# A change to a kernel

A Trainium2 kernel in Tile. Each change is traced through the code before it is run; then its result is given, and at the end why.

## The inputs

From the reference program:

~~~python
D_MODEL = 2048
BATCH = 1
SEQ = 256
DEPTH = 1
DEC_BATCH = 1
DEC_SEQ = 256
PAST_LEN = 128
D_MIX = D_MODEL
W_RG = D_MIX // 2
RG_BLOCKS = 4
RG_BS = W_RG // RG_BLOCKS
RG_C = 8.0
CONV_W = 4
CONV_LEFT = 2
GLA_HEADS = 4
GLA_DV = (D_MIX - W_RG) // GLA_HEADS
GLA_DK = GLA_DV // 2
GK_RANK = 16
GATE_NORM = 16.0
CHUNK = 64
D_FF = 4 * D_MODEL
EPS = 1e-6
QK_W = GLA_HEADS * GLA_DK
V_W = GLA_HEADS * GLA_DV
P_IN = 2 * W_RG + 2 * QK_W + 2 * V_W + 2 * GK_RANK
kernel_name = 'hymba_style_rglru_gla_encoder'
_drawn_inputs = setup_inputs
def setup_inputs(seed: int = 0) -> dict:
    key = jax.random.key(seed)
    ks = jax.random.split(key, 32)
    f32 = jnp.float32
    def nrm(k, shape, scale):
        return scale * jax.random.normal(k, shape, f32)
    def gain(k, n):
        return 1.0 + 0.05 * jax.random.normal(k, (DEPTH, n), f32)
    def lam(k):
        u = jax.random.uniform(k, (DEPTH, W_RG), f32, 0.9, 0.999)
        sg = u ** (1.0 / RG_C)
        return jnp.log(sg) - jnp.log1p(-sg)
    return {
        'x_prompt': jax.random.normal(ks[0], (BATCH, SEQ, D_MODEL), f32),
        'x_sample': jax.random.normal(ks[1], (DEC_BATCH, DEC_SEQ, D_MODEL), f32),
        'norm_mix_pre': gain(ks[2], D_MODEL),
        'w_in': nrm(ks[3], (DEPTH, D_MODEL, P_IN), D_MODEL ** -0.5),
        'rg_conv_w': nrm(ks[4], (DEPTH, CONV_W, W_RG), CONV_W ** -0.5),
        'rg_conv_b': nrm(ks[5], (DEPTH, W_RG), 0.02),
        'rg_a_w_fwd': nrm(ks[6], (DEPTH, RG_BLOCKS, RG_BS, RG_BS), RG_BS ** -0.5),
        'rg_a_b_fwd': nrm(ks[7], (DEPTH, W_RG), 0.02),
        'rg_i_w_fwd': nrm(ks[8], (DEPTH, RG_BLOCKS, RG_BS, RG_BS), RG_BS ** -0.5),
        'rg_i_b_fwd': nrm(ks[9], (DEPTH, W_RG), 0.02),
        'rg_lambda_fwd': lam(ks[10]),
        'rg_a_w_bwd': nrm(ks[11], (DEPTH, RG_BLOCKS, RG_BS, RG_BS), RG_BS ** -0.5),
        'rg_a_b_bwd': nrm(ks[12], (DEPTH, W_RG), 0.02),
        'rg_i_w_bwd': nrm(ks[13], (DEPTH, RG_BLOCKS, RG_BS, RG_BS), RG_BS ** -0.5),
        'rg_i_b_bwd': nrm(ks[14], (DEPTH, W_RG), 0.02),
        'rg_lambda_bwd': lam(ks[15]),
        'gla_gk_w_fwd': nrm(ks[16], (DEPTH, GK_RANK, QK_W), GK_RANK ** -0.5),
        'gla_gk_b_fwd': nrm(ks[17], (DEPTH, QK_W), 0.1),
        'gla_gk_w_bwd': nrm(ks[18], (DEPTH, GK_RANK, QK_W), GK_RANK ** -0.5),
        'gla_gk_b_bwd': nrm(ks[19], (DEPTH, QK_W), 0.1),
        'gla_norm': gain(ks[20], GLA_DV),
        'w_out': nrm(ks[21], (DEPTH, D_MIX, D_MODEL), D_MIX ** -0.5),
        'norm_mix_post': gain(ks[22], D_MODEL),
        'norm_ffn_pre': gain(ks[23], D_MODEL),
        'w_up': nrm(ks[24], (DEPTH, D_MODEL, D_FF), D_MODEL ** -0.5),
        'w_down': nrm(ks[25], (DEPTH, D_FF, D_MODEL), D_FF ** -0.5),
        'norm_ffn_post': gain(ks[26], D_MODEL),
    }
def setup_inputs(seed=0):
    import zlib
    import numpy as np
    out = dict(_drawn_inputs(seed))
    spreads = {}
    factors = {'rg_a_b_fwd': 40.523,
     'rg_i_b_fwd': 23.885,
     'rg_a_b_bwd': 42.371,
     'rg_i_b_bwd': 21.993,
     'gla_gk_b_fwd': 3.536,
     'gla_gk_b_bwd': 3.623}
    for name, (base, spread) in spreads.items():
        noise = np.random.default_rng([zlib.crc32(name.encode()), seed]).standard_normal(out[name].shape)
        drawn = base * np.exp(spread * noise) if base else spread * noise
        out[name] = __import__('jax').numpy.asarray(drawn.astype(out[name].dtype))
    for name, factor in factors.items():
        out[name] = (out[name] * factor).astype(out[name].dtype)
    return out
~~~

## The kernel

This version passes the check below.

~~~python
from collections import deque
from contextlib import ExitStack
import concourse.bass as bass
import concourse.tile as tile
from concourse import mybir
from concourse._compat import with_exitstack
from concourse.masks import make_identity
F32 = mybir.dt.float32
F32R = mybir.dt.float32r
I32 = mybir.dt.int32
AF = mybir.ActivationFunctionType
ALU = mybir.AluOpType
PSUM = bass.MemoryType.PSUM
DRAM = bass.MemoryType.DRAM
P = 128
D = 2048
KD = D // P
TOK = 512
SEQ = 256
NT = TOK // P
H = 4
DK = 128
DV = 256
CH = 64
RANK = 16
FF = 4 * D
NG = 8
GF = FF // P // NG
EPS = 1e-6
VC = 352
C_CONVW = 0
C_CONVB = 32
C_AF, C_IF, C_AB, C_IB = 40, 48, 56, 64
C_LAM = 72
C_GKF, C_GKB = 88, 92
C_GN = 96
NVEC = 98
class Item:
    def __init__(self, src, n, mm, pre=None, post=None):
        self.src, self.n, self.mm, self.pre, self.post = src, n, mm, pre, post
@with_exitstack
def hymba_kernel(ctx: ExitStack, tc: tile.TileContext, x, wz, wv, wg, wo, wu, wd, vec, gkw, nw, out):
    nc = tc.nc
    act, dve, pe, pool = nc.scalar, nc.vector, nc.tensor, nc.gpsimd
    const = ctx.enter_context(tc.tile_pool(name="const", bufs=1))
    ring = ctx.enter_context(tc.tile_pool(name="ring", bufs=3))
    actp = ctx.enter_context(tc.tile_pool(name="actp", bufs=1))
    mrp = ctx.enter_context(tc.tile_pool(name="mrp", bufs=1))
    psp = ctx.enter_context(tc.tile_pool(name="psp", bufs=1, space=PSUM))
    drp = ctx.enter_context(tc.tile_pool(name="drp", bufs=1, space=DRAM))
    ctx.enter_context(tc.manual_schedule())
    def bank(i):
        return psp.tile([P, 512], F32, tag=f"b{i}", name=f"b{i}")
    items = []
    raws, splits = {}, {}
    state = {"dma": 0, "split": 0}
    def issue_dma(upto):
        while state["dma"] <= upto and state["dma"] < len(items):
            i = state["dma"]
            r = ring.tile([P, 1024], F32, tag="raw", name="raw")
            nc.sync.dma_start(out=r[:, :items[i].n], in_=items[i].src)
            raws[i] = r
            state["dma"] += 1
    def issue_split(upto):
        while state["split"] <= upto and state["split"] < len(items):
            i = state["split"]
            n = items[i].n
            r = raws.pop(i)
            hi = ring.tile([P, 1024], F32R, tag="whi", name="whi")
            lo = ring.tile([P, 1024], F32R, tag="wlo", name="wlo")
            act.copy(hi[:, :n], r[:, :n])
            dve.tensor_tensor(out=lo[:, :n], in0=r[:, :n], in1=hi[:, :n].bitcast(F32), op=ALU.subtract)
            splits[i] = (hi, lo)
            state["split"] += 1
    queues = [deque(), deque()]
    def pop():
        for q in queues:
            if q:
                q.popleft()()
    vecs = const.tile([P, NVEC], F32, name="vecs")
    gkw_sb = const.tile([48, 512], F32, name="gkw_sb")
    ident = const.tile([P, P], F32, name="ident")
    ones = const.tile([P, P], F32, name="ones")
    maskf = const.tile([P, P], I32, name="maskf")
    maskb = const.tile([P, P], I32, name="maskb")
    smask = const.tile([P, 520], F32, name="smask")
    nsp = const.tile([P, 32], F32, name="nsp")
    lrT = const.tile([48, TOK], F32, name="lrT")
    stat = const.tile([P, 48], F32, name="stat")
    half = const.tile([P, 1], F32, name="half")
    mr = mrp.tile([P, KD, TOK], F32, tag="mr", name="mr")
    def mr_row(t):
        return mr[:, 4 * t:4 * t + 4, :].rearrange("p a b -> p (a b)")
    for t in range(NT):
        nc.sync.dma_start(out=mr_row(t), in_=x[t * P:(t + 1) * P, :])
    actH = actp.tile([P, KD, TOK], F32R, tag="actH", name="actH")
    actL = actp.tile([P, KD, TOK], F32R, tag="actL", name="actL")
    def table(name):
        if state.get("table") != name:
            act.preload_act_table_set(name)
            state["table"] = name
    def rstd_of(dst, src, n):
        pool.tensor_scalar(out=dst, in0=src, scalar1=1.0 / n, scalar2=EPS, op0=ALU.mult, op1=ALU.add)
        pool.tensor_tensor(out=dst, in0=dst, in1=half, op=ALU.pow)
    def split_T(h, t, j, b):
        ps = bank(b)
        for i in range(4):
            k = 4 * j + i
            pe.transpose(out=ps[:, i * P:(i + 1) * P], in_=h[:, k * P:(k + 1) * P], identity=ident)
        v = ps.rearrange("p (a b) -> p a b", b=P)
        hi = actH[:, 4 * j:4 * j + 4, t * P:(t + 1) * P]
        lo = actL[:, 4 * j:4 * j + 4, t * P:(t + 1) * P]
        act.copy(hi, v)
        dve.tensor_tensor(out=lo, in0=v, in1=hi.bitcast(F32), op=ALU.subtract)
    p1 = {}
    vs = {}
    def triple(ps, a, b, first, last):
        (ah, al), (bh, bl) = a, b
        pe.matmul(ps, lhsT=ah, rhs=bh, start=first, stop=False)
        pe.matmul(ps, lhsT=ah, rhs=bl, start=False, stop=False)
        pe.matmul(ps, lhsT=al, rhs=bh, start=False, stop=last)
    def v_mm(c, kp):
        def mm(hi, lo):
            if kp == 0:
                p1["vps"] = [bank(4 * (c % 2) + t) for t in range(NT)]
            for t in range(NT):
                ps = p1["vps"][t]
                for kk in range(2):
                    k = 2 * kp + kk
                    sl = slice(t * P, (t + 1) * P)
                    triple(ps[:, :VC], (actH[:, k, sl], actL[:, k, sl]),
                           (hi[:, kk * VC:(kk + 1) * VC], lo[:, kk * VC:(kk + 1) * VC]),
                           kp == 0 and kk == 0, kp == 7 and kk == 1)
        return mm
    def v_post(c):
        def post():
            v = p1["v"]
            for t in range(NT):
                ps = p1["vps"][t]
                if c == 0:
                    dve.tensor_copy(p1["lr"][:, t, :], ps[:, 0:48])
                    act.copy(v[:, t, 0:16], ps[:, 16:32])
                    act.copy(v[:, t, 16:VC - 32], ps[:, 48:VC])
                else:
                    o = c * VC - 32
                    (act.copy if t % 2 else dve.tensor_copy)(v[:, t, o:o + VC], ps[:, :VC])
            if c == 0:
                queues[0].append(lambda: None)
                queues[0].append(lr_transpose)
                queues[0].append(lr_evac)
        return post
    def lr_transpose():
        p1["lrps"] = bank(0)
        for t in range(NT):
            pe.transpose(out=p1["lrps"][:48, t * P:(t + 1) * P], in_=p1["lr"][:, t, :], identity=ident)
    def lr_evac():
        act.copy(lrT, p1["lrps"][:48, :])
    for c in range(3):
        for kp in range(8):
            items.append(Item(wv[c, kp], 2 * VC, v_mm(c, kp), None, v_post(c) if kp == 7 else None))
    items[0].pre = lambda: open_p1()
    rot = {"n": 0}
    MAINB = [0, 1, 6, 7]
    def main_bank():
        b = bank(MAINB[rot["n"] % 4])
        rot["n"] += 1
        return b
    def zT_items(f, evac):
        st = {}
        def mk(hf):
            def mm(hi, lo):
                if hf == 0:
                    st["ps"] = main_bank()
                for kk in range(8):
                    k = 8 * hf + kk
                    sl = slice(kk * P, (kk + 1) * P)
                    triple(st["ps"], (hi[:, sl], lo[:, sl]), (actH[:, k, :], actL[:, k, :]), k == 0, k == 15)
            return mm
        items.append(Item(wz[f, 0], 1024, mk(0)))
        items.append(Item(wz[f, 1], 1024, mk(1), None, lambda: evac(st["ps"])))
    def wk(tag, dt=F32, shape=(P, TOK)):
        return p1["pool"].tile(list(shape), dt, tag=tag, name=tag)
    gd = {}
    def q_evac(h):
        def f(ps):
            q = wk("q")
            act.activation(q, ps, AF.Copy, scale=DK ** -0.5)
            gd["q", h] = q
        return f
    def k_evac(h):
        def f(ps):
            k = wk("k")
            dve.tensor_copy(k, ps)
            gd["k", h] = k
            steps = gla_steps(h)
            queues[0].extend(steps)
        return f
    def rev(t, lo, hi):
        return t[:, lo:hi][:, ::-1]
    def gla_steps(h):
        s = {}
        mA = mr[:, 8 + 2 * h, :]
        mB = mr[:, 9 + 2 * h, :]
        hv = slice(h * DV, (h + 1) * DV)
        v = p1["v"]
        def lg(d, b):
            ps = bank(b)
            pe.matmul(ps, lhsT=gkw_sb[32 * d:32 * d + RANK, h * DK:(h + 1) * DK],
                      rhs=lrT[32 * d:32 * d + RANK, :], start=True, stop=True)
            s["lg", d] = ps
        tmp = {}
        def dec_a():
            table("exp_and_others")
            for d in range(2):
                ps = s["lg", d]
                bias = vecs[:, (C_GKF, C_GKB)[d] + h:(C_GKF, C_GKB)[d] + h + 1]
                tmp[d] = (wk("t1"), wk("t2")) if d == 0 else (mA, mB)
                m, e = tmp[d]
                act.activation(e, ps, AF.Abs, bias=bias)
                act.activation(e, e, AF.Exp, scale=-1.0)
                dve.tensor_scalar(out=m, in0=ps, scalar1=bias, scalar2=0.0, op0=ALU.add, op1=ALU.min)
        def dec_b():
            table("natural_log")
            for d in range(2):
                m, e = tmp[d]
                act.activation(e, e, AF.Ln, bias=1.0)
                dve.tensor_tensor(out=m, in0=m, in1=e, op=ALU.subtract)
                if d == 0:
                    dve.tensor_tensor_scan(out=e, data0=smask[:, 0:TOK], data1=m, initial=0.0,
                                           op0=ALU.mult, op1=ALU.add)
                else:
                    dve.tensor_tensor_scan(out=rev(e, 0, TOK), data0=rev(smask, 1, TOK + 1), data1=rev(m, 0, TOK),
                                           initial=0.0, op0=ALU.mult, op1=ALU.add)
                c3 = e.rearrange("p (c i) -> p c i", i=CH)
                last = c3[:, :, CH - 1:CH] if d == 0 else c3[:, :, 0:1]
                dve.tensor_tensor(out=m.rearrange("p (c i) -> p c i", i=CH), in0=last.to_broadcast([P, 8, CH]),
                                  in1=c3, op=ALU.subtract)
        def dec_c():
            table("exp_and_others")
            for d in range(2):
                m, e = tmp[d]
                c3 = e.rearrange("p (c i) -> p c i", i=CH)
                last = c3[:, :, CH - 1:CH] if d == 0 else c3[:, :, 0:1]
                qe, ke, ks = wk(f"qe{d}"), wk(f"ke{d}"), wk(f"ks{d}")
                dec = p1["dec"].tile([P, 8], F32, tag=f"dec{d}", name=f"dec{d}")
                act.activation(qe, e, AF.Exp, scale=1.0 / 16)
                act.activation(ke, e, AF.Exp, scale=-1.0 / 16)
                act.activation(ks, m, AF.Exp, scale=1.0 / 16)
                act.activation(dec, last.rearrange("p a b -> p (a b)"), AF.Exp, scale=1.0 / 16)
                q, k = gd["q", h], gd["k", h]
                dve.tensor_tensor(out=qe, in0=qe, in1=q, op=ALU.mult)
                dve.tensor_tensor(out=ke, in0=ke, in1=k, op=ALU.mult)
                dve.tensor_tensor(out=ks, in0=ks, in1=k, op=ALU.mult)
                s["qe", d], s["ke", d], s["ks", d], s["dec", d] = qe, ke, ks, dec
        def attn(d, b):
            ps = bank(b)
            for t in range(NT):
                sl = slice(t * P, (t + 1) * P)
                pe.matmul(ps[:, sl], lhsT=s["ke", d][:, sl], rhs=s["qe", d][:, sl], start=True, stop=True)
            s["at", d] = ps
        def select(d):
            dst = (mA, mB)[d]
            pool.memset(dst, 0.0)
            m = (maskf, maskb)[d]
            for t in range(NT):
                sl = slice(t * P, (t + 1) * P)
                dve.copy_predicated(out=dst[:, sl], mask=m, data=s["at", d][:, sl])
            if d == 1:
                dve.tensor_tensor(out=mA, in0=mA, in1=mB, op=ALU.add)
        def ksT(d, b):
            ps = bank(b)
            for t in range(NT):
                sl = slice(t * P, (t + 1) * P)
                pe.transpose(out=ps[:, sl], in_=s["ks", d][:, sl], identity=ident)
            s["ktps", d] = ps
        def ksT_evac(d):
            kt = wk(f"ke{d}")
            act.copy(kt, s["ktps", d])
            s["kt", d] = kt
        def kv(d, c, b):
            ps = bank(b)
            r0 = (c % 2) * CH
            for sq in range(2):
                t = 2 * sq + c // 2
                pe.matmul(ps[:, sq * DV:(sq + 1) * DV], lhsT=s["kt", d][r0:r0 + CH, t * P:(t + 1) * P],
                          rhs=v[r0:r0 + CH, t, hv], start=True, stop=True)
            s["kv", d, c] = ps
        order = {0: [0, 1, 2], 1: [3, 2, 1]}
        home = {(0, 0): "ks0", (0, 1): "t1", (0, 2): "t2", (1, 0): "ks1", (1, 1): "t3", (1, 2): None}
        def state_up(d, n):
            c = order[d][n]
            nxt = c + 1 if d == 0 else c - 1
            tg = home[d, n]
            S = mB if tg is None else wk(tg)
            ps = s["kv", d, c]
            if n == 0:
                dve.tensor_copy(S, ps)
            else:
                prev = s["S", d, c]
                for sq in range(2):
                    sl = slice(sq * DV, (sq + 1) * DV)
                    dve.scalar_tensor_tensor(out=S[:, sl], in0=prev[:, sl],
                                             scalar=s["dec", d][:, 4 * sq + c:4 * sq + c + 1],
                                             in1=ps[:, sl], op0=ALU.mult, op1=ALU.add)
            s["S", d, nxt] = S
        def o_intra(m, b):
            ps = bank(b)
            s["o", m] = ps
            vv = slice(h * DV + m * P, h * DV + (m + 1) * P)
            for t in range(NT):
                sl = slice(t * P, (t + 1) * P)
                pe.matmul(ps[:, sl], lhsT=v[:, t, vv], rhs=mA[:, sl], start=(t == 0), stop=False)
        def o_inter(d, m):
            ps = s["o", m]
            cs = (1, 2, 3) if d == 0 else (0, 1, 2)
            for c in cs:
                for sq in range(2):
                    o = sq * DV + m * P
                    sl = slice(sq * SEQ + c * CH, sq * SEQ + (c + 1) * CH)
                    pe.matmul(ps[:, sl], lhsT=s["S", d, c][:, o:o + P], rhs=s["qe", d][:, sl],
                              start=False, stop=(d == 1 and c == cs[-1] and sq == 1))
        def s0():
            lg(0, 3)
            lg(1, 4)
        def s4():
            attn(0, 2)
            attn(1, 3)
            ksT(0, 4)
            ksT(1, 5)
        def s5():
            select(0)
            select(1)
            ksT_evac(0)
            ksT_evac(1)
            kv(0, 0, 2)
            kv(0, 1, 3)
            kv(0, 2, 4)
            kv(1, 3, 5)
        def s6():
            for n in range(3):
                state_up(0, n)
            state_up(1, 0)
            kv(1, 2, 2)
            kv(1, 1, 3)
            for m in range(2):
                o_intra(m, 4 + m)
                o_inter(0, m)
        def s7():
            state_up(1, 1)
            state_up(1, 2)
            for m in range(2):
                o_inter(1, m)
        def s8():
            for m in range(2):
                dst = (mA, mB)[m]
                act.copy(dst, s["o", m])
                sq = wk(f"ke{m}")
                act.activation(sq, s["o", m], AF.Square)
                s["sq", m] = sq
            ps = bank(2)
            for m in range(2):
                pe.matmul(ps, lhsT=ones, rhs=s["sq", m], start=(m == 0), stop=(m == 1))
            s["ss"] = ps
        def s9():
            r = wk("rs")
            table("sqrt_and_others")
            act.activation(r, s["ss"], AF.Sqrt, scale=1.0 / DV, bias=stat[:, 47:48])
            dve.reciprocal(out=r, in_=r)
            for m in range(2):
                dst = (mA, mB)[m]
                dve.scalar_tensor_tensor(out=dst, in0=dst, scalar=vecs[:, C_GN + m:C_GN + m + 1], in1=r,
                                         op0=ALU.mult, op1=ALU.mult)
            gd["done", h] = True
        return [s0, dec_a, dec_b, dec_c, s4, s5, s6, s7, s8, s9]
    rg = {}
    def rx_evac(ft):
        n, m = divmod(ft, 2)
        def f(ps):
            xp = p1["xp"]
            act.copy(xp[:, :, 2:2 + SEQ], ps.rearrange("p (s t) -> p s t", s=2))
            xc = wk(f"xc{m}")
            x3 = xc.rearrange("p (s t) -> p s t", s=2)
            dve.tensor_scalar(out=x3, in0=xp[:, :, 0:SEQ], scalar1=vecs[:, C_CONVW + ft:C_CONVW + ft + 1],
                              scalar2=vecs[:, C_CONVB + ft:C_CONVB + ft + 1], op0=ALU.mult, op1=ALU.add)
            for j in range(1, 4):
                c = C_CONVW + 8 * j + ft
                dve.scalar_tensor_tensor(out=x3, in0=xp[:, :, j:j + SEQ], scalar=vecs[:, c:c + 1], in1=x3,
                                         op0=ALU.mult, op1=ALU.add)
            if m == 0:
                rg["xch"] = wk("xch", F32R, (P, 2, TOK))
                rg["xcl"] = wk("xcl", F32R, (P, 2, TOK))
            act.copy(rg["xch"][:, m, :], xc)
            dve.tensor_tensor(out=rg["xcl"][:, m, :], in0=xc, in1=rg["xch"][:, m, :].bitcast(F32), op=ALU.subtract)
            rg["xc", m] = xc
        return f
    def gate_item(ft):
        n, m = divmod(ft, 2)
        s = {}
        cols = (C_AF, C_IF, C_AB, C_IB)
        def mm(hi, lo):
            for g in range(4):
                ps = main_bank()
                for kt in range(2):
                    sl = slice((2 * g + kt) * P, (2 * g + kt + 1) * P)
                    triple(ps, (hi[:, sl], lo[:, sl]), (rg["xch"][:, kt, :], rg["xcl"][:, kt, :]), kt == 0, kt == 1)
                s["ps", g] = ps
        def post():
            table("sigmoid_and_others")
            for g in range(4):
                o = wk(f"g{g}")
                act.activation(o, s["ps", g], AF.Sigmoid, bias=vecs[:, cols[g] + ft:cols[g] + ft + 1])
                s["g", g] = o
            s["T", 0], s["T", 1] = mr[:, ft, :], wk("T")
            for d in range(2):
                act.activation(s["T", d], s["g", 2 * d], AF.Tanh, scale=nsp[:, 16 + 8 * d + ft:17 + 8 * d + ft])
            queues[1].extend([r1, lambda: r2(0), lambda: r2(1)])
        def r1():
            table("exp_and_others")
            for d in range(2):
                act.activation(s["g", 2 * d], s["g", 2 * d], AF.Exp, scale=nsp[:, 8 * d + ft:8 * d + ft + 1])
            table("sqrt_and_others")
            for d in range(2):
                act.activation(s["T", d], s["T", d], AF.Sqrt)
            xc = rg["xc", m]
            for d in range(2):
                dve.tensor_tensor(out=s["g", 2 * d + 1], in0=s["g", 2 * d + 1], in1=xc, op=ALU.mult)
        def r2(d):
            a, i, T = s["g", 2 * d], s["g", 2 * d + 1], s["T", d]
            dve.scalar_tensor_tensor(out=T, in0=a, scalar=1.0, in1=T, op0=ALU.add, op1=ALU.mult)
            dve.tensor_tensor(out=i, in0=i, in1=T, op=ALU.mult)
            for sq in range(2):
                lo, hi = sq * SEQ, (sq + 1) * SEQ
                w = (lambda t: t[:, lo:hi]) if d == 0 else (lambda t: rev(t, lo, hi))
                dve.tensor_tensor_scan(out=w(T), data0=w(a), data1=w(i), initial=0.0, op0=ALU.mult, op1=ALU.add)
            if d == 1:
                dve.tensor_tensor(out=mr[:, ft, :], in0=s["T", 0], in1=s["T", 1], op=ALU.add)
                rg["done", ft] = True
        items.append(Item(wg[ft], 1024, mm, None, post))
    def g_evac(j):
        def f(ps):
            assert gd.get(("done", j // 2))
            t = wk("q")
            table("sigmoid_and_others")
            act.activation(t, ps, AF.Sigmoid)
            dve.tensor_tensor(out=t, in0=t, in1=ps, op=ALU.mult)
            dve.tensor_tensor(out=mr[:, 8 + j, :], in0=mr[:, 8 + j, :], in1=t, op=ALU.mult)
        return f
    def gate_evac(j):
        def f(ps):
            assert rg.get(("done", j))
            t, u = wk("k"), wk("q")
            table("sigmoid_and_others")
            act.activation(t, ps, AF.Square)
            dve.tensor_scalar(out=t, in0=t, scalar1=0.044715, scalar2=1.0, op0=ALU.mult, op1=ALU.add)
            dve.tensor_tensor(out=t, in0=t, in1=ps, op=ALU.mult)
            act.activation(u, t, AF.Tanh, scale=0.7978845608028654)
            dve.scalar_tensor_tensor(out=u, in0=u, scalar=1.0, in1=ps, op0=ALU.add, op1=ALU.mult)
            dve.scalar_tensor_tensor(out=mr[:, j, :], in0=mr[:, j, :], scalar=0.5, in1=u, op0=ALU.mult, op1=ALU.mult)
        return f
    for n in range(4):
        zT_items(n, q_evac(n))
        if n:
            gate_item(2 * n - 2)
        zT_items(4 + n, k_evac(n))
        if n:
            gate_item(2 * n - 1)
        zT_items(8 + 2 * n, rx_evac(2 * n))
        zT_items(9 + 2 * n, rx_evac(2 * n + 1))
    for j in range(8):
        zT_items(24 + j, g_evac(j))
        if j < 2:
            gate_item(6 + j)
    for j in range(8):
        zT_items(16 + j, gate_evac(j))
    def open_p1():
        st = ExitStack()
        p1["stack"] = st
        p1["pool"] = st.enter_context(tc.tile_pool(name="p1", bufs=1))
        p1["dec"] = st.enter_context(tc.tile_pool(name="decp", bufs=1))
        p1["v"] = wk("v", F32, (P, NT, H * DV))
        p1["lr"] = wk("lr", F32, (P, NT, 48))
        p1["xp"] = wk("xp", F32, (P, 2, SEQ + 3))
        pool.memset(p1["xp"][:, :, 0:2], 0.0)
        pool.memset(p1["xp"][:, :, SEQ + 2:SEQ + 3], 0.0)
    p2 = {}
    KPO = [4, 5, 6, 7, 0, 1, 2, 3]
    def mix_split(kp, s):
        sl = slice(s * 256, (s + 1) * 256)
        ks = slice(2 * kp, 2 * kp + 2)
        act.copy(actH[:, ks, sl], mr[:, ks, sl])
        dve.tensor_tensor(out=actL[:, ks, sl], in0=mr[:, ks, sl], in1=actH[:, ks, sl].bitcast(F32), op=ALU.subtract)
    def open_p2():
        while queues[0] or queues[1]:
            pop()
        p1["stack"].close()
        p2["f"] = ctx.enter_context(tc.tile_pool(name="fp", bufs=1))
        p2["pool"] = ctx.enter_context(tc.tile_pool(name="p2", bufs=2))
        p2["wpost"] = p2["f"].tile([P, D], F32, tag="wpost", name="wpost")
        nc.sync.dma_start(out=p2["wpost"], in_=nw[1:2, :].to_broadcast([P, D]))
    def g2_mm(s, c, j, kp):
        def mm(hi, lo):
            if j == 0:
                b0 = 2 * (c % 2)
                p2["ps"] = [bank(b0), bank(b0 + 1)]
            for i in range(2):
                t = 2 * s + i
                sl = slice(t * P, (t + 1) * P)
                for kk in range(2):
                    k = 2 * kp + kk
                    triple(p2["ps"][i], (actH[:, k, sl], actL[:, k, sl]),
                           (hi[:, kk * 512:(kk + 1) * 512], lo[:, kk * 512:(kk + 1) * 512]),
                           j == 0 and kk == 0, j == 7 and kk == 1)
        return mm
    def g2_pre(s, c, j):
        def pre():
            if s == 0 and c == 0:
                if j == 0:
                    open_p2()
                    mix_split(KPO[0], 0)
                if j < 7:
                    mix_split(KPO[j + 1], 0)
            if s == 0 and c == 1:
                mix_split(KPO[j], 1)
            if c == 0 and j == 0:
                p2["mw"] = [p2["pool"].tile([P, D], F32, tag=f"mw{i}", name=f"mw{i}", bufs=1) for i in range(2)]
            if s == 0 and c == 2 and j == 0:
                nc.sync.dma_start(out=mr_row(0), in_=x[0:P, :])
                nc.sync.dma_start(out=mr_row(1), in_=x[P:2 * P, :])
                nc.sync.dma_start(out=mr_row(3), in_=nw[2:3, :].to_broadcast([P, D]))
        return pre
    def g2_post(s, c):
        def post():
            for i in range(2):
                t = 2 * s + i
                ps = p2["ps"][i]
                sl = slice(c * 512, (c + 1) * 512)
                dve.tensor_tensor(out=p2["mw"][i][:, sl], in0=ps, in1=p2["wpost"][:, sl], op=ALU.mult)
                jk = p2["pool"].tile([P, 512], F32, tag="jk", name="jk")
                act.activation(jk, ps, AF.Square, accum_out=stat[:, 4 + 4 * t + c:5 + 4 * t + c])
                if c == 3:
                    queues[0].extend(tail_steps(t, p2["mw"][i]))
        return post
    x1d = drp.tile([TOK, D], F32, name="x1d")
    def tail_steps(t, mw):
        slot = mr_row(t % 2)
        rs = stat[:, 20 + t:21 + t]
        rs2 = stat[:, 24 + t:25 + t]
        def a():
            dve.tensor_reduce(out=rs, in_=stat[:, 4 + 4 * t:8 + 4 * t], axis=mybir.AxisListType.X, op=ALU.add)
            rstd_of(rs, rs, D)
            dve.scalar_tensor_tensor(out=mw, in0=mw, scalar=rs, in1=slot, op0=ALU.mult, op1=ALU.add)
            act.activation(slot, mw, AF.Square, accum_out=rs2)
            rstd_of(rs2, rs2, D)
        def b():
            nc.scalar.dma_start(out=x1d[t * P:(t + 1) * P, :], in_=mw)
            dve.scalar_tensor_tensor(out=slot, in0=mw, scalar=rs2, in1=mr_row(3), op0=ALU.mult, op1=ALU.mult)
        def c():
            split_T(slot, t, 0, 4)
            split_T(slot, t, 1, 5)
        def d():
            split_T(slot, t, 2, 6)
            split_T(slot, t, 3, 7)
            if t < 2:
                nc.scalar.dma_start(out=slot, in_=x[(t + 2) * P:(t + 3) * P, :])
        return [a, b, c, d]
    for s in range(2):
        for c in range(4):
            for j, kp in enumerate(KPO):
                items.append(Item(wo[c, kp], 1024, g2_mm(s, c, j, kp), g2_pre(s, c, j),
                                  g2_post(s, c) if j == 7 else None))
    def up_items(g, fi, banks, sl):
        st = {}
        w = sl.stop - sl.start
        ft = g * GF + fi
        def mk(hf):
            def mm(hi, lo):
                if g == 0 and fi == 0 and hf == 0 and sl.start == 0:
                    p2["fH"] = p2["f"].tile([P, GF, TOK], F32R, tag="fH", name="fH")
                    p2["fL"] = p2["f"].tile([P, GF, TOK], F32R, tag="fL", name="fL")
                if hf == 0:
                    st["ps"] = bank(banks[fi % len(banks)])
                for kk in range(8):
                    k = 8 * hf + kk
                    ws = slice(kk * P, (kk + 1) * P)
                    triple(st["ps"][:, :w], (hi[:, ws], lo[:, ws]), (actH[:, k, sl], actL[:, k, sl]), k == 0, k == 15)
            return mm
        def post():
            ps = st["ps"][:, :w]
            r = p2["pool"].tile([P, 512], F32, tag="jk", name="jk")
            f = p2["pool"].tile([P, 512], F32, tag="ft", name="ft")
            act.activation(r[:, :w], ps, AF.Relu)
            dve.scalar_tensor_tensor(out=f[:, :w], in0=ps, scalar=0.0, in1=r[:, :w], op0=ALU.max, op1=ALU.mult)
            act.copy(p2["fH"][:, fi, sl], f[:, :w])
            dve.tensor_tensor(out=p2["fL"][:, fi, sl], in0=f[:, :w], in1=p2["fH"][:, fi, sl].bitcast(F32),
                              op=ALU.subtract)
        items.append(Item(wu[ft, 0], 1024, mk(0)))
        items.append(Item(wu[ft, 1], 1024, mk(1), None, post))
    def down_items(g):
        last = g == NG - 1
        for c in range(4):
            st = {}
            for kp in range(4):
                def mm(hi, lo, c=c, kp=kp, st=st):
                    if kp == 0:
                        b0 = 4 if c % 2 == 0 else 0
                        st["ps"] = [bank(b0 + t) for t in range(NT)]
                    for t in range(NT):
                        sl = slice(t * P, (t + 1) * P)
                        for kk in range(2):
                            k = 2 * kp + kk
                            triple(st["ps"][t], (p2["fH"][:, k, sl], p2["fL"][:, k, sl]),
                                   (hi[:, kk * 512:(kk + 1) * 512], lo[:, kk * 512:(kk + 1) * 512]),
                                   k == 0, k == GF - 1)
                def post(c=c, st=st):
                    cs = slice(c * 512, (c + 1) * 512)
                    for t in range(NT):
                        y = p2["y"][:, t, cs]
                        if g == 0:
                            if t % 2:
                                act.copy(y, st["ps"][t])
                            else:
                                dve.tensor_copy(y, st["ps"][t])
                            continue
                        dve.tensor_tensor(out=y, in0=st["ps"][t], in1=y, op=ALU.add)
                        if last:
                            jk = p2["pool"].tile([P, 512], F32, tag="jk", name="jk")
                            act.activation(jk, y, AF.Square, accum_out=stat[:, 4 + 4 * t + c:5 + 4 * t + c])
                            dve.tensor_tensor(out=y, in0=y, in1=p2["wpost2"][:, cs], op=ALU.mult)
                    if last and c == 3:
                        for t in range(NT):
                            final(t)
                def pre(c=c, kp=kp):
                    if g == 0 and c == 0 and kp == 0:
                        while queues[0]:
                            pop()
                        p2["y"] = mrp.tile([P, NT, D], F32, tag="mr", name="y")
                        p2["wpost2"] = p2["f"].tile([P, D], F32, tag="wpost", name="wpost2")
                        nc.sync.dma_start(out=p2["wpost2"], in_=nw[3:4, :].to_broadcast([P, D]))
                    if last and c == 0 and kp == 0:
                        p2["x1"] = actp.tile([P, NT, D], F32, tag="actH", name="x1")
                        for t in range(NT):
                            nc.scalar.dma_start(out=p2["x1"][:, t, :], in_=x1d[t * P:(t + 1) * P, :])
                items.append(Item(wd[g, c, kp], 1024, mm, pre, post if kp == 3 else None))
    def final(t):
        rs = stat[:, 20 + t:21 + t]
        dve.tensor_reduce(out=rs, in_=stat[:, 4 + 4 * t:8 + 4 * t], axis=mybir.AxisListType.X, op=ALU.add)
        rstd_of(rs, rs, D)
        dve.scalar_tensor_tensor(out=p2["x1"][:, t, :], in0=p2["y"][:, t, :], scalar=rs, in1=p2["x1"][:, t, :],
                                 op0=ALU.mult, op1=ALU.add)
        (nc.sync, nc.scalar)[t % 2].dma_start(out=out[t * P:(t + 1) * P, :], in_=p2["x1"][:, t, :])
    for fi in range(GF):
        up_items(0, fi, [0, 1, 2, 3], slice(0, 256))
    for fi in range(GF):
        up_items(0, fi, [4, 5, 6, 7], slice(256, 512))
    for g in range(NG):
        if g:
            for fi in range(GF):
                up_items(g, fi, [4, 5, 6, 7], slice(0, TOK))
        down_items(g)
    make_identity(nc, ident)
    pool.memset(half, -0.5)
    p0s = ExitStack()
    p0 = p0s.enter_context(tc.tile_pool(name="p0", bufs=2))
    wpre = p0.tile([P, D], F32, name="wpre", bufs=1)
    nc.scalar.dma_start(out=wpre, in_=nw[0:1, :].to_broadcast([P, D]))
    nc.scalar.dma_start(out=vecs, in_=vec)
    nc.scalar.dma_start(out=gkw_sb, in_=gkw)
    issue_dma(2)
    for t in range(NT):
        hh = p0.tile([P, D], F32, tag="h", name="h")
        act.activation(hh, mr_row(t), AF.Square, accum_out=stat[:, t:t + 1])
        rstd_of(stat[:, t:t + 1], stat[:, t:t + 1], D)
        dve.scalar_tensor_tensor(out=hh, in0=mr_row(t), scalar=stat[:, t:t + 1], in1=wpre, op0=ALU.mult, op1=ALU.mult)
        for j in range(4):
            split_T(hh, t, j, (4 * t + j) % 8)
    pool.memset(ones, 1.0)
    pool.memset(stat[:, 47:48], EPS)
    pool.memset(smask, 1.0)
    pool.memset(smask[:, 0:512].rearrange("p (c i) -> p c i", i=CH)[:, :, 0:1], 0.0)
    pool.memset(smask[:, 512:513], 0.0)
    mt = p0.tile([P, 2, P], F32, name="mt", bufs=1)
    pool.affine_select(out=mt[:, 0, :], in_=ones, pattern=[[1, P]], compare_op=ALU.is_ge, fill=0.0, base=0,
                       channel_multiplier=-1)
    pool.affine_select(out=mt[:, 1, :], in_=ones, pattern=[[-1, P]], compare_op=ALU.is_ge, fill=0.0, base=0,
                       channel_multiplier=1)
    pool.memset(mt[0:CH, 0, CH:P], 0.0)
    pool.memset(mt[CH:P, 1, 0:CH], 0.0)
    dve.tensor_copy(maskf, mt[:, 0, :])
    dve.tensor_copy(maskb, mt[:, 1, :])
    lam = vecs[:, C_LAM:C_LAM + 16]
    e = p0.tile([P, 6, 16], F32, name="sp", bufs=1)
    table("natural_log_exp_and_others")
    act.activation(e[:, 0], lam, AF.Abs)
    act.activation(e[:, 0], e[:, 0], AF.Exp, scale=-1.0)
    dve.tensor_scalar(out=e[:, 1], in0=e[:, 0], scalar1=2.0, scalar2=None, op0=ALU.add)
    dve.reciprocal(out=e[:, 1], in_=e[:, 1])
    dve.tensor_tensor(out=e[:, 1], in0=e[:, 0], in1=e[:, 1], op=ALU.mult)
    dve.tensor_tensor(out=e[:, 2], in0=e[:, 1], in1=e[:, 1], op=ALU.mult)
    dve.memset(e[:, 3], 2.0 / 17)
    for k in range(15, 0, -2):
        dve.tensor_tensor(out=e[:, 3], in0=e[:, 3], in1=e[:, 2], op=ALU.mult)
        dve.tensor_scalar(out=e[:, 3], in0=e[:, 3], scalar1=2.0 / k, scalar2=None, op0=ALU.add)
    dve.tensor_tensor(out=e[:, 3], in0=e[:, 3], in1=e[:, 1], op=ALU.mult)
    dve.tensor_scalar(out=e[:, 4], in0=lam, scalar1=-1.0, scalar2=0.0, op0=ALU.mult, op1=ALU.max)
    dve.tensor_tensor(out=e[:, 3], in0=e[:, 3], in1=e[:, 4], op=ALU.add)
    dve.tensor_scalar(out=nsp[:, 0:16], in0=e[:, 3], scalar1=-8.0, scalar2=None, op0=ALU.mult)
    dve.tensor_scalar(out=nsp[:, 16:32], in0=e[:, 3], scalar1=4.0, scalar2=None, op0=ALU.mult)
    p0s.close()
    issue_split(2)
    issue_dma(5)
    for i, it in enumerate(items):
        if it.pre:
            it.pre()
        it.mm(*splits.pop(i))
        pop()
        issue_split(i + 3)
        issue_dma(i + 6)
        if it.post:
            it.post()
_INS = ["x", "wz", "wv", "wg", "wo", "wu", "wd", "vec", "gkw", "nw"]
def _pack(inputs):
    import numpy as np
    g = {k: np.asarray(v) for k, v in inputs.items()}
    c = np.ascontiguousarray
    a = {}
    a["x"] = c(np.concatenate([g["x_prompt"].reshape(-1, D), g["x_sample"].reshape(-1, D)], 0))
    w = g["w_in"][0]
    rx, rgt, q, k, v, gg, lrf, lrb = np.split(w, [1024, 2048, 2560, 3072, 4096, 5120, 5136], axis=1)
    z = np.concatenate([q, k, rx, rgt, gg], 1)
    def stat_tiles(m):
        n = m.shape[1] // P
        return c(m.reshape(2, 8, P, n, P).transpose(3, 0, 2, 1, 4).reshape(n, 2, P, 1024))
    a["wz"] = stat_tiles(z)
    vv = np.concatenate([lrf, v[:, :16], lrb, v[:, 16:]], 1)
    a["wv"] = c(vv.reshape(8, 2, P, 3, VC).transpose(3, 0, 2, 1, 4).reshape(3, 8, P, 2 * VC))
    gates = np.stack([g[n][0] for n in ("rg_a_w_fwd", "rg_i_w_fwd", "rg_a_w_bwd", "rg_i_w_bwd")], 0)
    a["wg"] = c(gates.reshape(4, 4, 2, P, 2, P).transpose(1, 4, 3, 0, 2, 5).reshape(8, P, 1024))
    def mov_tiles(m):
        n = m.shape[0] // 256
        return c(m.reshape(n, 2, P, 4, 512).transpose(3, 0, 2, 1, 4).reshape(4, n, P, 1024))
    a["wo"] = mov_tiles(g["w_out"][0])
    a["wu"] = stat_tiles(g["w_up"][0])
    a["wd"] = c(g["w_down"][0].reshape(NG, 4, 2, P, 4, 512).transpose(0, 4, 1, 3, 2, 5).reshape(NG, 4, 4, P, 1024))
    cols = [g["rg_conv_w"][0].reshape(4, 8, P).transpose(2, 0, 1).reshape(P, 32)]
    for n in ("rg_conv_b", "rg_a_b_fwd", "rg_i_b_fwd", "rg_a_b_bwd", "rg_i_b_bwd", "rg_lambda_fwd", "rg_lambda_bwd",
              "gla_gk_b_fwd", "gla_gk_b_bwd", "gla_norm"):
        cols.append(g[n][0].reshape(-1, P).T)
    a["vec"] = c(np.concatenate(cols, 1))
    gk = np.zeros((48, 512), g["gla_gk_w_fwd"].dtype)
    gk[0:16] = g["gla_gk_w_fwd"][0]
    gk[32:48] = g["gla_gk_w_bwd"][0]
    a["gkw"] = gk
    a["nw"] = c(np.stack([g[n][0] for n in ("norm_mix_pre", "norm_mix_post", "norm_ffn_pre", "norm_ffn_post")], 0))
    return a
def kernel(**inputs):
    import concourse.bacc as _bacc
    import concourse.tile as _tile
    from concourse import mybir as _mybir
    from concourse.bass_utils import run_bass_kernel_spmd as _run
    packed = _pack(inputs)
    nc = _bacc.Bacc("TRN2", target_bir_lowering=False, num_devices=1)
    arrays, args = {}, []
    for name in _INS:
        arr = packed[name]
        arrays[f"in_{name}_dram"] = arr
        args.append(nc.dram_tensor(f"in_{name}_dram", arr.shape, _mybir.dt.from_np(arr.dtype), kind="ExternalInput").ap())
    args.append(nc.dram_tensor("out_0_dram", (TOK, D), F32, kind="ExternalOutput").ap())
    with _tile.TileContext(nc) as tc:
        hymba_kernel(tc, *args)
    r = _run(nc, [arrays], core_ids=[0])
    o = r.results[0]["out_0_dram"]
    return o[:SEQ].reshape(1, SEQ, D), o[SEQ:].reshape(1, SEQ, D)
~~~

## The check

Each version is built for the chip and then run in the instruction-level simulator with its race detector on. The run must end, and the outputs must be finite and agree with the reference within bounds. A version can fail by a data race, a semaphore race, a deadlock, NaN or inf, wrong values, a read of memory that it has not written, or a refusal by the build. The simulator fills memory that was never written with NaN and refuses most reads of bytes that still belong to an earlier tile. Tile gives a tile its slot at its first write; tiles of one tag take their slots in the order in which the code first writes them, while other ready work may be reordered; a deadlock over slots is found when the kernel is built. The race detector takes semaphore waits and drains, with what follows from them, as order. Queue order serves between TensorE's matmuls and transposes, except in the row-tile case below; on another engine it does not order a compute instruction's write after an earlier compute instruction's read, whatever the distance. It also counts as data races, when nothing orders them, two engines on one PSUM bank and 32-partition quadrant, reads included; two matmuls from different row tiles of one tiling mode into one bank and quadrant; and two Pool instructions in which different Q7 cores both read or both write the same 16 partitions, the cores being counted from each operand's start partition. A wait on an engine's compute instruction covers its earlier compute instructions. Most reads of SBUF or PSUM bytes last written under another tensor's name are refused, padding included.

## Change 1, to the kernel above

~~~diff
--- before.py
+++ after.py
@@ -122,7 +122,7 @@
     def v_mm(c, kp):
         def mm(hi, lo):
             if kp == 0:
-                p1["vps"] = [bank(4 * (c % 2) + t) for t in range(NT)]
+                p1["vps"] = [bank(4 * ((c + 1) % 2) + t) for t in range(NT)]
             for t in range(NT):
                 ps = p1["vps"][t]
                 for kk in range(2):
@@ -150,7 +150,7 @@
                 queues[0].append(lr_evac)
         return post
     def lr_transpose():
-        p1["lrps"] = bank(0)
+        p1["lrps"] = bank(4)
         for t in range(NT):
             pe.transpose(out=p1["lrps"][:48, t * P:(t + 1) * P], in_=p1["lr"][:, t, :], identity=ident)
     def lr_evac():
@@ -178,6 +178,7 @@
             return mm
         items.append(Item(wz[f, 0], 1024, mk(0)))
         items.append(Item(wz[f, 1], 1024, mk(1), None, lambda: evac(st["ps"])))
+        return items[-1]
     def wk(tag, dt=F32, shape=(P, TOK)):
         return p1["pool"].tile(list(shape), dt, tag=tag, name=tag)
     gd = {}
@@ -328,22 +329,22 @@
             ksT(0, 4)
             ksT(1, 5)
         def s5():
+            ksT_evac(0)
+            ksT_evac(1)
             select(0)
             select(1)
-            ksT_evac(0)
-            ksT_evac(1)
-            kv(0, 0, 2)
-            kv(0, 1, 3)
-            kv(0, 2, 4)
-            kv(1, 3, 5)
+            kv(0, 0, 4)
+            kv(0, 1, 5)
+            kv(0, 2, 2)
+            kv(1, 3, 3)
         def s6():
             for n in range(3):
                 state_up(0, n)
             state_up(1, 0)
-            kv(1, 2, 2)
-            kv(1, 1, 3)
+            kv(1, 2, 4)
+            kv(1, 1, 5)
             for m in range(2):
-                o_intra(m, 4 + m)
+                o_intra(m, 2 + m)
                 o_inter(0, m)
         def s7():
             state_up(1, 1)
@@ -357,6 +358,7 @@
                 sq = wk(f"ke{m}")
                 act.activation(sq, s["o", m], AF.Square)
                 s["sq", m] = sq
+        def s8b():
             ps = bank(2)
             for m in range(2):
                 pe.matmul(ps, lhsT=ones, rhs=s["sq", m], start=(m == 0), stop=(m == 1))
@@ -371,7 +373,7 @@
                 dve.scalar_tensor_tensor(out=dst, in0=dst, scalar=vecs[:, C_GN + m:C_GN + m + 1], in1=r,
                                          op0=ALU.mult, op1=ALU.mult)
             gd["done", h] = True
-        return [s0, dec_a, dec_b, dec_c, s4, s5, s6, s7, s8, s9]
+        return [s0, dec_a, dec_b, dec_c, s4, s5, s6, s7, s8, s8b, s9]
     rg = {}
     def rx_evac(ft):
         n, m = divmod(ft, 2)
@@ -439,7 +441,7 @@
     def g_evac(j):
         def f(ps):
             assert gd.get(("done", j // 2))
-            t = wk("q")
+            t = wk("rs")
             table("sigmoid_and_others")
             act.activation(t, ps, AF.Sigmoid)
             dve.tensor_tensor(out=t, in0=t, in1=ps, op=ALU.mult)
@@ -471,7 +473,7 @@
         if j < 2:
             gate_item(6 + j)
     for j in range(8):
-        zT_items(16 + j, gate_evac(j))
+        last_g1 = zT_items(16 + j, gate_evac(j))
     def open_p1():
         st = ExitStack()
         p1["stack"] = st
@@ -489,6 +491,13 @@
         ks = slice(2 * kp, 2 * kp + 2)
         act.copy(actH[:, ks, sl], mr[:, ks, sl])
         dve.tensor_tensor(out=actL[:, ks, sl], in0=mr[:, ks, sl], in1=actH[:, ks, sl].bitcast(F32), op=ALU.subtract)
+    def g1_end(post):
+        def f():
+            mix_split(KPO[0], 0)
+            mix_split(KPO[1], 0)
+            post()
+        return f
+    last_g1.post = g1_end(last_g1.post)
     def open_p2():
         while queues[0] or queues[1]:
             pop()
@@ -516,8 +525,7 @@
             if s == 0 and c == 0:
                 if j == 0:
                     open_p2()
-                    mix_split(KPO[0], 0)
-                if j < 7:
+                elif j < 7:
                     mix_split(KPO[j + 1], 0)
             if s == 0 and c == 1:
                 mix_split(KPO[j], 1)
@@ -562,7 +570,8 @@
             split_T(slot, t, 3, 7)
             if t < 2:
                 nc.scalar.dma_start(out=slot, in_=x[(t + 2) * P:(t + 3) * P, :])
-        return [a, b, c, d]
+        nop = lambda: None
+        return [a, nop, b, nop, c, nop, d]
     for s in range(2):
         for c in range(4):
             for j, kp in enumerate(KPO):
~~~

### Trace

1. The diff, hunk by hunk.
   - `v_mm`: column group c takes banks 4-7, 0-3, 4-7 instead of 0-3, 4-7, 0-3.
   - `lr_transpose`: bank 4 instead of 0.
   - `zT_items` returns its second item.
   - `s5`: the `ksT_evac` calls come first, and the kv products go to banks 4, 5, 2, 3.
   - `s6`: kv(1,2) and kv(1,1) go to banks 4 and 5, `o_intra` to banks 2 and 3.
   - `s8` is split into `s8` and `s8b`, making 11 steps per head.
   - `g_evac`: tag `rs` instead of `q`.
   - `last_g1` and `g1_end`: two `mix_split` calls move into the post of the last projection item, and `g2_pre` drops them.
   - `tail_steps`: three `nop` entries, making 7 steps per token tile. It touches `queues[0]`, tags `mw0`/`mw1`, `mr` rows and banks 4-7.

2. V phase. Does lr's bank 4 collide with an open group? `v_post(0)` reads banks 4-7 and queues a no-op, `lr_transpose` and `lr_evac`. They run in the first three items of c=1, whose matmuls hold banks 0-3. Bank 4 is next taken at kp 0 of c=2, after `lr_evac` was written. The first zT items take bank 0, whose c=1 reads are already emitted. The suspicion has no overlap left to stand on.

3. Banks in `s5`. `ksT_evac(0)` and `(1)` read banks 4 and 5 before kv(0,0,4) and kv(0,1,5). `select(0)` and `select(1)` read banks 2 and 3 before kv(0,2,2) and kv(1,3,3). The new `kt` takes tag `ke0`/`ke1`, whose last readers are the attn matmuls of `s4`. Each new bank tile waits only on reads written earlier.

4. `s6` to `s8b`. `state_up(0,0..2)` reads banks 4, 5, 2 and `state_up(1,0)` reads bank 3. Only then come kv(1,2,4), kv(1,1,5), `o_intra(0,2)` and `o_intra(1,3)`. `s7` reads banks 4 and 5 and closes the o groups in 2 and 3. No main item touches those banks, since `MAINB` is 0, 1, 6, 7. `s8b` takes bank 2 after both ScalarE reads of `s["o", 0]`. kv uses row starts 0 and 64: bank 4 gets c=0 then c=2 (both row 0), bank 5 gets c=1 twice (row 64). Changes from lg's row 32 or from full-height matmuls in a bank are separated by an evacuation. The first `o_intra` matmul has `start=True` and clears its whole bank's bits, as the Trainium skill's PSUM page gives the zero region. Nothing else starts a group there before `s7`.

5. Does the eleventh step leave `q` or `k` unread when they are replaced? After `k_evac(0)`, 9 items pass to `k_evac(1)`, leaving 2 steps. The next intervals are 10 items, leaving 3 and then 4. For head 2, `q_evac(3)` comes after 7 pops: 3 old steps, then s0, dec_a, dec_b, dec_c. The loop calls `pop()` before `it.post()`, so `dec_c` has read `q`. For head 3, 15 steps are queued and `dec_c` is pop 8, while `g_evac(0)` comes at pop 7. It now uses `rs`, which no pending step holds across calls, so head 3's `q` survives.

6. Assertions. Head 3's `s9` is pop 15. From `k_evac(3)`: gate 1, rx 5, g0 7, gate 8, g1 10, gate 11, g2 13, g3 15. `g_evac(6)` needs `("done", 3)` and comes later. Head 2 is done at pop 4. `gate_evac` uses `q` and `k` after that. All hold.

7. `mix_split` move. `last_g1` is the j=7 second item. Its mm, the last reader of the old `actH`/`actL`, is emitted before its post. `mix_split(4,0)` and `(5,0)` read `mr` rows 8-11, finished by `g_evac(0..3)`. `g2_pre` then makes `KPO[2..7]` for j=1..6, each one item ahead of its matmul. All eight pairs are covered once, and the p1 pool is not involved.

8. Tail steps. When is the old `mw1` last read, against the first write of the new one? `g2_post(0, 3)` extends the queue for t=0 and then for t=1, with `return [a, nop, b, nop, c, nop, d]`. The 14 entries are: 1 a0, 2 nop, 3 b0, 4 nop, 5 c0, 6 nop, 7 d0, 8 a1, 9 nop, 10 b1, 11 nop, 12 c1, 13 nop, 14 d1. The queue was empty before, as `open_p2` drained it, and `queues[1]` cannot supply extra pops from queue 0.

9. Pass s=1. Its first pre calls `tile(... tag=f"mw{i}" ... bufs=1)` for both, but the slot is taken at first write. That is in `g2_post(1, 0)`, the post of item j=7:
   `dve.tensor_tensor(out=p2["mw"][i][:, sl], in0=ps, ...)`.
   Items j=0..7 make eight pops, the eighth before this post. Emitted by then: all of t=0, and a1. For i=0 the old `mw0` had its last reads in b0 (pop 3), so the new one can take the slot.

10. For i=1 the old `mw1` is still needed. Step b1 holds `nc.scalar.dma_start(out=x1d[...], in_=mw)` and `dve.scalar_tensor_tensor(out=slot, in0=mw, ...)`, and runs at pop 10, in item c=1, j=1. With one slot, the new `mw1` waits for the release of the old tile, which depends on every accessor, b1 included. The kernel sets `tc.manual_schedule()`, and the waiting VectorE write precedes b1's VectorE read in that engine's order. With four steps per tile, b1 was pop 6 and d1 pop 8, all before the same post. Now the write waits on an instruction queued behind it.

11. Remaining tail uses. The s=1 tails take 14 pops, within the 16 items of `up_items(0, fi, ..., slice(0, 256))`, before columns 256-511 are read. The `mr` rows reload in `d`, ahead of use by t=2 and 3. Nothing there fails sooner.

12. Weighing. The bank rotation, the `rs` tag and the moved splits close. The `mw1` slot cycle does not depend on timing: first write at pop 8, last old read at pop 10, one buffer. It should be found while building, before any value is computed, as a deadlock over the slot of `mw1`.

Verdict before the run: it deadlocks (chance of passing: 3 in 100).

### Result

The version deadlocked.

~~~text
DeadlockException: Deadlock detected!
Tile mw1_5018 (needed by I-5213, InstTensorTensor from kernel.py::545) is waiting for a slot of tag 'mw1' (without tag= or offset=, a tile's tag is its name) of pool 'p2' (bufs=1); all of that tag's slots are held by mw1_4377.
Tile raw_5234 (needed by I-5235, InstDMACopy from kernel.py::61) is waiting for a slot of tag 'raw' (without tag= or offset=, a tile's tag is its name) of pool 'ring' (bufs=3); all of that tag's slots are held by raw_5150, raw_5183, raw_5208.
If the tiles on a line above must be live at the same time, raise bufs= for their tag or give some of them another tag.
  line 777, in kernel: with _tile.TileContext(nc) as tc:
~~~

## Trying a fix

Steps 9 and 10 found this: I-5213 at line 545 is the first write of `mw1_5018`, and `mw1_4377` holds the only slot until b1 at pop 10. `raw_5234` is likely stalled behind it. A repair can bring b1 to pop 8; fewer no-ops do that without a second 8 KiB buffer.

~~~diff
--- before.py
+++ after.py
@@ -572,5 +572,5 @@
                 nc.scalar.dma_start(out=slot, in_=x[(t + 2) * P:(t + 3) * P, :])
         nop = lambda: None
-        return [a, nop, b, nop, c, nop, d]
+        return [a, b, nop, c, nop, d]
     for s in range(2):
         for c in range(4):
~~~

Each tail has six entries, so a1 is pop 7 and b1 pop 8. The eighth item calls `pop()` before its post writes the new `mw1`, so every reader of the old one is already written. There is no spare pop. Both tails end at pop 12, within the 16 items before columns 256-511 are read, and the no-ops before c and d stay. The remaining risk is a fault elsewhere in the change that the deadlock hid. Chance of passing: 91 in 100.

The patched version passed the check.

The run confirms that the `mw1` order was the fault and that nothing behind it fails the check; the patched version was not run on a chip. It cures the fault and adds no wait, but gives up the no-op between `a` and `b` in every tail. Another place is `g2_post`: queueing the two tails alternately, with all no-ops kept, would put b1 at pop 6 (not run). The run tested no hunk alone.

## Why change 1 failed

The first write of a new tile of a one-slot tag waits for the last use of the old tile. Under `manual_schedule()`, if such a use stands later in the same engine's order, or depends on an instruction that does, the engine waits for an instruction queued behind its own. That a slot is given at first write is the stated checker rule; Tile releases it only after every access of the old tile, and the message shows `mw1_4377` still holding it. Before the change, four entries per tail kept that order, with two pops to spare.

On a chip. The build stops while the instructions are being ordered, so no program exists and nothing reaches a chip.

The trace in hindsight. The forecast was right, and for the real cause. Step 10 decided it, with steps 8 and 9 supplying the counts; all three hold. The trace did not foresee the `raw` line, which likely follows from the same blocked write. The bank rotation, the `rs` tag and the moved `mix_split` calls stay in the patched version, so its pass settles those doubts together for the simulator, though not one by one.

To carry over. When steps are added to a queue that is popped once per item, recount the pop at which each single-slot tile is last read against the item that first writes its successor, for the last tile queued as well as the first.
